# A change to a kernel

A Trainium2 kernel in raw Bass. Each change is traced through the code before it is run; then its result is given, and at the end why.

## The inputs

From the reference program:

~~~python
D_MODEL = 1024
BATCH = 1
SEQ = 512
DEPTH = 1
GRID_W = 64
CTX_LEN = 256
HEAD_DIM = 64
BRANCH_W = 256
N_BRANCH = 4
A_HQ = 4
A_HKV = 2
C_HQ = 4
C_HKV = 2
WINDOW = 128
Q_BLOCK = 128
F_GROUPS = 4
F_GROUP_W = 64
G_HEADS = 4
G_DK = 64
G_DV = 64
G_CHUNK = 32
N_EXPERTS = 16
N_GROUPS = 4
EXPERTS_PER_GROUP = N_EXPERTS // N_GROUPS
TOP_K = 2
D_EXPERT = 256
ROPE_THETA = 10000.0
EPS = 1e-6
MOD_CHUNKS = 6
IN_WIDTHS = (
    A_HQ * HEAD_DIM, A_HKV * HEAD_DIM, A_HKV * HEAD_DIM,
    F_GROUPS * F_GROUP_W,
    C_HQ * HEAD_DIM, C_HKV * HEAD_DIM, C_HKV * HEAD_DIM,
    G_HEADS * G_DK, G_HEADS * G_DK, G_HEADS * G_DK,
    G_HEADS * G_DV, G_HEADS * G_DV,
    N_BRANCH * D_MODEL,
)
IN_SPLITS = tuple(int(v) for v in np.cumsum(IN_WIDTHS)[:-1])
IN_COLS = int(sum(IN_WIDTHS))
kernel_name = 'hybrid_gated_branch_dit_trunk'
_drawn_inputs = setup_inputs
def setup_inputs(seed: int = 0) -> dict:
    key = jax.random.key(seed)
    ks = jax.random.split(key, 24)
    f32 = jnp.float32
    def nrm(k, shape, fan_in, gain=1.0):
        return jax.random.normal(k, shape, f32) * (gain * fan_in ** -0.5)
    def gain_vec(k, shape):
        return 1.0 + 0.05 * jax.random.normal(k, shape, f32)
    return {
        'x': jax.random.normal(ks[0], (BATCH, SEQ, D_MODEL), f32),
        'c': jax.random.normal(ks[1], (BATCH, D_MODEL), f32),
        'ctx': jax.random.normal(ks[2], (BATCH, CTX_LEN, D_MODEL), f32),
        'c_ctx': jax.random.normal(ks[3], (D_MODEL,), f32),
        'mod_w': nrm(ks[4], (DEPTH, D_MODEL, MOD_CHUNKS * D_MODEL), D_MODEL, 0.5),
        'mod_b': 0.01 * jax.random.normal(ks[5], (DEPTH, MOD_CHUNKS * D_MODEL), f32),
        'norm1_g': gain_vec(ks[6], (DEPTH, D_MODEL)),
        'norm2_g': gain_vec(ks[7], (DEPTH, D_MODEL)),
        'w_in': nrm(ks[8], (DEPTH, D_MODEL, IN_COLS), D_MODEL),
        'qnorm_a': gain_vec(ks[9], (DEPTH, HEAD_DIM)),
        'knorm_a': gain_vec(ks[10], (DEPTH, HEAD_DIM)),
        'qnorm_c': gain_vec(ks[11], (DEPTH, HEAD_DIM)),
        'knorm_c': gain_vec(ks[12], (DEPTH, HEAD_DIM)),
        'sink_c': 0.5 * jax.random.normal(ks[13], (DEPTH, C_HQ), f32),
        'hgrn_lb_logits': 0.5 * jax.random.normal(ks[14], (2, DEPTH, G_HEADS * G_DK), f32),
        'hgrn_onorm_g': gain_vec(ks[15], (DEPTH, G_DV)),
        'w_branch': nrm(ks[16], (DEPTH, N_BRANCH, BRANCH_W, D_MODEL), BRANCH_W),
        'w_out': nrm(ks[17], (DEPTH, D_MODEL, D_MODEL), D_MODEL),
        'router_w': nrm(ks[18], (D_MODEL, N_EXPERTS), D_MODEL),
        'router_b': 0.01 * jax.random.normal(ks[19], (N_EXPERTS,), f32),
        'moe_w1': nrm(ks[20], (DEPTH, N_EXPERTS, D_MODEL, D_EXPERT), D_MODEL),
        'moe_w3': nrm(ks[21], (DEPTH, N_EXPERTS, D_MODEL, D_EXPERT), D_MODEL),
        'moe_w2': nrm(ks[22], (DEPTH, N_EXPERTS, D_EXPERT, D_MODEL), D_EXPERT),
    }
def setup_inputs(seed=0):
    import zlib
    import numpy as np
    out = dict(_drawn_inputs(seed))
    spreads = {}
    factors = {'ctx': 3.568,
     'qnorm_a': 7.944,
     'knorm_a': 8.0,
     'qnorm_c': 7.936,
     'knorm_c': 7.038,
     'sink_c': 8.0,
     'hgrn_onorm_g': 4.815}
    for name, (base, spread) in spreads.items():
        noise = np.random.default_rng([zlib.crc32(name.encode()), seed]).standard_normal(out[name].shape)
        drawn = base * np.exp(spread * noise) if base else spread * noise
        out[name] = jnp.asarray(drawn.astype(out[name].dtype))
    for name, factor in factors.items():
        out[name] = (out[name] * factor).astype(out[name].dtype)
    return out
~~~

## The kernel

This version passes the check below. Parts that the changes do not touch are left out, as marked.

~~~python
from contextlib import ExitStack
import numpy as np
import concourse.bass as bass
from concourse import mybir
ALU = mybir.AluOpType
ACT = mybir.ActivationFunctionType
AX = mybir.AxisListType
F32 = mybir.dt.float32
P = 128
D = 1024
KD = D // P
SEQ, CTX = 512, 256
XT, CT = SEQ // P, CTX // P
NT = XT + CT
HD = 64
BW = 256
# ... lines 17 to 25 left out
CW = 512
RING = 3
GRID_W = 64
TABLE = ["ident", "tri_fw", "tri_bw", "rem_fw", "rem_bw", "win_prev", "win_next", "before", "ones", "iota"]
IND = len(TABLE) * P
LOW = IND + NCH
DFT = LOW + 16
TOK = DFT + 256
EOFF = TOK + 2 * XT
# ... lines 35 to 41 stand in the diff
GATE_ORDER = [3, 1, 0, 2]
def proj_groups():
    out = []
    for n, load in enumerate(LOADS):
        if load[0] != "in":
            continue
        c = load[1]
# ... lines 49 to 70 left out
def build(nc, A, out):
    ctx = ExitStack()
    with ctx:
# ... lines 74 to 82 left out
        cond = sb("cond", [P, KD, 2])
# ... lines 84 to 102 left out
        arena = sb("arena", [P, 49152])
        def region(at, *shape):
            n = int(np.prod(shape))
            v = arena[:, at:at + n]
            if len(shape) == 1:
                return v
            names = "abcd"[:len(shape)]
            return v.rearrange(f"p ({' '.join(names)}) -> p {' '.join(names)}", **dict(zip(names, shape)))
        SLOT = (KD + 2) * CW
        R_RING, R_HT, R_HC, R1 = 0, 15360, 19456, 21504
        R_YT, R_QK, R_V, R_G = 27648, 31744, 36352, 37888
        ring = region(R_RING, RING, KD + 2, CW)
        hT = region(R_HT, KD, SEQ)
        hcT = region(R_HC, KD, CTX)
        xin = region(R1, NT, D)
        yT = region(R_YT, NB, 2, SEQ)
        fuT = yT[:, 1]
        qk = region(R_QK, NT, 12, HD)
        v = region(R_V, NT, BW)
        gf = region(R_G, NT, 512)
        kout = gf
        gv = region(R_G + 3072, NT, BW)
        qinT = region(R_G + 4608, XT, 4, P)
        H = region(R_G + 6656, 4, 18, HD)
        kinT = region(R_HC, XT, 4, P)
        gq = region(R_YT, XT, BW)
        gg = region(R_YT + 2048, XT, BW)
        yG = gg
        hf, hlog, hrem, hcum, hncum = (region(R1 + a * 512, 512) for a in range(5))
        hk = region(R1 + 2560, 2, 512)
        egate = region(R1 + 3584, XT, BW)
        lb, omlb = region(R1 + 4608, 512), region(R1 + 5120, 512)
        Vexp = region(R1, 2, 4, NCH, HD)
        attT = region(R1 + 2048, 2, 2, 2, P)
        osb = region(R1 + 3072, 4, HD)
        osq = region(R1 + 3328, 4, HD)
        mrow = region(R_YT, 4, CW)
        macc = region(R_YT + 3072, 2, CW)
# ... lines 141 to 151 left out
        th = region(R_HC, 2, SEQ)
        gtmp = region(R_HC + 1024, 2, SEQ)
# ... lines 154 to 170 left out
        at1 = [R_G, 0, SLOT, 2 * SLOT]
        w13 = [region(a, 2, KD, FE) for a in at1]
        w2 = [[region(a, D), region(b, D)] for a, b in
              ((R_G + 2 * WE, R_G + 2 * WE + D), (R1 + 2048, R1 + 3072), (2 * WE, SLOT + 2 * WE), (2 * SLOT + 2 * WE, R_V))]
        rt = region(R_HC, 2048)
        ps = ctx.enter_context(nc.psum_tensor("ps", [P, 8, 512], F32))
# ... lines 177 to 182 left out
        ring_in = [sem(f"ring_in{i}") for i in range(RING)]
        ring_used = [sem(f"ring_used{i}") for i in range(RING)]
        mrow_mm, mrow_ready, mrowT = sem("mrow_mm"), sem("mrow_ready"), sem("mrowT")
        macc_ready, macc_mm = sem("macc_ready"), sem("macc_mm")
        dft_in, wb_in, xr_in, out_done = sem("dft_in"), sem("wb_in"), sem("xr_in"), sem("out_done")
        moe_in = [sem(f"moe_in{q}") for q in range(4)]
        rowsT, cols_ready, econd_ready, cond_ready = sem("rowsT"), sem("cols_ready"), sem("econd_ready"), sem("cond_ready")
        a1_ready, ssq_done, xn_done = sem("a1_ready"), sem("ssq_done"), sem("xn_done")
        xT_done, cT_done, hT_x, hT_c = sem("xT_done"), sem("cT_done"), sem("hT_x"), sem("hT_c")
        pj_mm, pj_done, qk_zero = sem("pj_mm"), sem("pj_done"), sem("qk_zero")
        lb_zero, lb_exp, dve_step, act_step, pool_step = sem("lb_zero"), sem("lb_exp"), sem("dve_step"), sem("act_step"), sem("pool_step")
        f_ready, log_ready, cum_done, ex_ready, kq_ready = sem("f_ready"), sem("log_ready"), sem("cum_done"), sem("ex_ready"), sem("kq_ready")
        qkinT_done, qinT_ready, kinT_ready, hgrn1_done = sem("qkinT_done"), sem("qinT_ready"), sem("kinT_ready"), sem("hgrn1_done")
        vexp_ready, kv_done, state_step = sem("vexp_ready"), sem("kv_done"), sem("state_step")
        att_done, attm_ready, o_done, o_read, yG_ready = sem("att_done"), sem("attm_ready"), sem("o_done"), sem("o_read"), sem("yG_ready")
# ... lines 198 to 203 left out
        silu_q = sem("silu_q")
# ... lines 205 to 225 left out
        def last_group(chunk):
            return max(g for g, x in enumerate(groups) if x[1] == chunk) + 1
        def ring_value(n):
            return sum(32 if LOADS[m][0] == "gate" else 16 for m in range(n % RING, n + 1, RING))
        def used_value(n):
            return n // RING + 1
        gates = gate_steps()
        fill = fillers()
# ... lines 234 to 240 stand in the diff
            with eng.If(n > 0):
                with eng.Fori(1, n + 1) as r:
                    body(r)
        def over_experts(eng, body):
            body(0, 0)
            with eng.Fori(0, NE // 4 - 1) as i:
                for o in range(1, 5):
# ... lines 248 to 258 left out
        def _(sp):
# ... lines 260 to 262 left out
            def load(n):
                if n >= RING:
                    sp.wait_ge(ring_used[n % RING], used_value(n - RING))
                what, c = LOADS[n][0], LOADS[n][1]
                dst, ready = ring[:, n % RING, 0:KD, :], ring_in[n % RING]
                if what == "gate":
                    half = LOADS[n][2]
                    at = GATE0 + c * D + half * CW
                    sp.dma_start(dst, wi[:, :, at:at + CW]).then_inc(ready, 16)
                    sp.dma_start(ring[:, n % RING, KD:KD + 2, :],
                                 A["w_branch"][0, c].rearrange("(k p) n -> p k n", p=P)[:, :, half * CW:(half + 1) * CW]).then_inc(ready, 16)
                else:
                    src = {"mod": mw, "in": wi, "out": wo}[what]
                    sp.dma_start(dst, src[:, :, c * CW:(c + 1) * CW]).then_inc(ready, 16)
# ... lines 277 to 326 left out
            sp.wait_ge(ring_used[(N_OUT - 1) % RING], used_value(N_OUT - 1))
# ... lines 328 to 331 left out
            for n in range(N_OUT, N_LOADS):
                sp.wait_ge(ring_used[n % RING], used_value(n))
# ... lines 334 to 349 left out
        def _(pe):
            def mm(o, l, r, start, stop):
                return nc.tensor.matmul(o, l, r, start=start, stop=stop, skip_group_check=True)
# ... lines 353 to 357 left out
            pe.wait_ge(cond_ready, 1)
            for n in range(4):
                pe.wait_ge(ring_in[n % RING], ring_value(n))
                for k in range(KD):
                    last = mm(ps[0:2, 4 + n, :], cond[:, k, :], ring[:, n % RING, k, :], k == 0, k == KD - 1)
                last.then_inc(mrow_mm, 1)
                pe.wait_ge(mrow_mm, n + 1)
                nc.tensor.sem_inc(ring_used[n % RING], 1)
# ... lines 366 to 370 left out
            def mod_sum(m):
                pe.wait_ge(macc_ready, m + 1)
                for j in range(4):
                    last = mm(ps[:, 5, 4 * m + j:4 * m + j + 1], mod_acc(m)[:, j * P:(j + 1) * P], const("ones")[:, 0:1], True, True)
                last.then_inc(macc_mm, 1)
# ... lines 376 to 388 left out
            def proj(g):
                n, c, kind, t = groups[g]
                slot = n % RING
                pe.wait_ge(ring_in[slot], ring_value(n))
                if g >= 2:
                    pe.wait_ge(pj_done, g - 1)
                bank = 6 + g % 2
                lo, hi = {0: (256, 512), 2: (0, 256), 4: (0, 256)}.get(c, (0, 512)) if t >= XT else {1: (256, 512)}.get(c, (0, 512))
                for k in range(KD):
                    w = ring[:, slot, k, :]
                    if kind == "feat":
                        last = mm(ps[:, bank, :], w[:, t * P:(t + 1) * P], hT[:, k, :], k == 0, k == KD - 1)
                    elif t >= XT:
                        last = mm(ps[:, bank, 0:hi - lo], hcT[:, k, (t - XT) * P:(t - XT + 1) * P], w[:, lo:hi], k == 0, k == KD - 1)
                    else:
                        last = mm(ps[:, bank, 0:hi - lo], hT[:, k, t * P:(t + 1) * P], w[:, lo:hi], k == 0, k == KD - 1)
                last.then_inc(pj_mm, 1)
                if g + 1 == len(groups) or groups[g + 1][0] != n:
                    pe.wait_ge(pj_mm, g + 1)
                    nc.tensor.sem_inc(ring_used[slot], 1)
            def log_sums(i):
# ... lines 410 to 413 left out
                mm(ps[:, 0, 0:256], const("rem_fw"), hlog[:, 0:256], True, True)
                mm(ps[:, 0, 256:512], const("rem_bw"), hlog[:, 256:512], True, True)
                if t < XT:
                    mm(ps[:, 1, 0:256], const("tri_fw"), hlog[:, 0:256], True, True)
                    mm(ps[:, 1, 256:512], const("tri_bw"), hlog[:, 256:512], True, True)
                for b in range(4):
                    last = mm(ps[:, 2, b * NCH:(b + 1) * NCH], hlog[:, b * P:(b + 1) * P], tab[:, IND:IND + NCH], True, True)
                last.then_inc(cum_done, 1)
            def turn_qk_in(i):
# ... lines 423 to 426 left out
                if t >= 1:
                    pe.wait_ge(qinT_ready, t)
                    pe.wait_ge(kinT_ready, t)
# ... lines 430 to 434 left out
            def chunk_kv(pos):
                if pos == 0:
                    pe.wait_ge(qinT_ready, XT)
                    pe.wait_ge(kinT_ready, XT)
                for d in range(2):
                    s = 2 * pos + d
                    t = (fw_tiles, bw_tiles)[d][pos]
                    pe.wait_ge(vexp_ready, s + 1)
                    if pos >= 1:
                        pe.wait_ge(state_step, 16 * pos)
                    for h in range(4):
                        r, pair = (h % 2) * HD, h // 2
                        last = mm(ps[r:r + HD, 3 + d, pair * 256:(pair + 1) * 256],
                                  kout[:, t, d * 256 + h * HD:d * 256 + (h + 1) * HD],
                                  Vexp[:, s % 2, h].rearrange("p j e -> p (j e)"), True, True)
                    last.then_inc(kv_done, 1)
            def chunk_att(t):
                if t >= 1:
                    pe.wait_ge(attm_ready, t)
                for d in range(2):
                    for h in range(4):
                        r, pair = (h % 2) * HD, h // 2
                        at = d * 256 + pair * P
                        last = mm(ps[:, h % 2, at:at + P], kinT[r:r + HD, t, 2 * d + pair, :],
                                  qinT[r:r + HD, t, 2 * d + pair, :], True, True)
                last.then_inc(att_done, 1)
            def chunk_out(t):
                if t == 0:
                    pe.wait_ge(state_step, 16 * (NT - 1) + 12)
                pe.wait_ge(attm_ready, t + 1)
                if t >= 1:
                    pe.wait_ge(o_read, t)
                for h in range(4):
                    par, pair = h % 2, h // 2
                    r = par * HD
                    bank, at = 2 + par, pair * HD
                    vh = gv[:, t, h * HD:(h + 1) * HD]
                    for d in range(2):
                        mm(ps[:, bank, at:at + HD], attT[:, par, d, pair, :], vh, d == 0, False)
                    for d in range(2):
                        for j in range(NCH):
                            slot = 4 * t + j + 1 if d == 0 else 16 - (4 * t + j)
                            last = mm(ps[j * CH:(j + 1) * CH, bank, at:at + HD],
                                      qinT[r:r + HD, t, 2 * d + pair, j * CH:(j + 1) * CH],
                                      H[r:r + HD, 2 * d + pair, slot, :], False, d == 1)
                last.then_inc(o_done, 1)
            def gate_part(g, part):
                b, half, j, n = gates[g]
                bank, flight = gate_bank(g)
                at = j * P
                if part == 0:
                    pe.wait_ge(ring_in[n % RING], ring_value(n))
                    if g >= flight:
                        pe.wait_ge(th_ready, g - flight + 1)
                for k in range(4 * part, 4 * part + 4):
                    last = mm(ps[:, bank, :], ring[:, n % RING, k, at:at + P], hT[:, k, :], k == 0, k == KD - 1)
# ... lines 491 to 494 left out
                for k in range(2):
                    last = mm(ps[:, bank + 1, :], ring[:, n % RING, KD + k, at:at + P], yT[:, b, k, :], k == 0, k == 1)
                last.then_inc(gate_mm, 1)
                if j == 3:
                    pe.wait_ge(gate_mm, g + 1)
                    nc.tensor.sem_inc(ring_used[n % RING], 1)
            def gate(g):
                gate_part(g, 0)
                gate_part(g, 1)
            def turn_y(j, bank):
                y, ft = (yG, yA, yC)[j // 2], j % 2
                for t in range(XT):
                    last = turn(ps[:, bank, t * P:(t + 1) * P], y[:, t, ft * P:(ft + 1) * P])
# ... lines 508 to 539 stand in the diff
                for ft in range(2):
                    last = mm(ps[:, 2 + 2 * (t % 2), ft * 256:(ft + 1) * 256], fuT[:, ft, t * P:(t + 1) * P],
                              tab[:, DFT:DFT + 256], True, True)
                last.then_inc(fgc_done, 1)
            pe.wait_ge(gcs_ready, XT)
            pe.wait_ge(dft_in, 16)
            for ft in range(2):
                for s in range(XT):
                    for c in range(2):
                        last = mm(ps[:, 2 + 2 * ft, :], gcs[:, s, ft * 256 + c * P:ft * 256 + (c + 1) * P],
                                  dftL[:, c, s, :], s == 0 and c == 0, s == XT - 1 and c == 1)
# ... lines 551 to 558 stand in the diff
            pairs = [0, 2, 6, 8, 4, 10]
            for j in range(7):
                if j >= 2:
                    pe.wait_ge(qkT_ready, j - 1)
                for t in range(XT):
                    if j < 6:
                        src = qk[:, t, pairs[j]:pairs[j] + 2, :]
# ... lines 566 to 569 left out
            def scores(u):
                br, h, t = units[u]
                par, pair, kk = h // 2, (h % 2) + (2 if br else 0), 1 if br else 0
# ... lines 573 to 577 left out
                q = qT[r:r + HD, pair, t * P:(t + 1) * P]
                if br == 0:
                    mm(S[:, 0:512], q, kT[r:r + HD, kk, 0:512], True, True)
                    last = mm(S[:, 512:768], q, kT[r:r + HD, kk, 512:768], True, True)
                else:
                    tiles, _ = unit_keys(br, t)
                    mm(S[:, 256:512], q, kT[r:r + HD, kk, 512:768], True, True)
                    for i, kt in enumerate(tiles[2:]):
                        at = 512 + i * P
                        if kt != t:
                            mm(S[:, at:at + P], ident, const("win_prev" if kt < t else "win_next"), True, False)
                        last = mm(S[:, at:at + P], q, kT[r:r + HD, kk, kt * P:(kt + 1) * P], kt == t, True)
# ... lines 590 to 597 left out
            def probs_v(u):
# ... lines 599 to 604 left out
                at = (P if br else 0) + (h // 2) * HD
                for i, kt in enumerate(tiles):
                    last = mm(ps[:, 4, 0:HD], PT[:, u % 2, i * P:(i + 1) * P], v[:, kt, at:at + HD],
# ... lines 608 to 628 left out
            for g in range(16, 32):
                if g in (20, 24):
                    pe.wait_ge(mcast_ready, (g - 20) // 4 + 1)
                    for k in range(KD):
                        last = mm(ps[:, 4 + k // 4, (k % 4) * P:(k % 4 + 1) * P], mcast[:, k, :], ident, True, True)
# ... lines 634 to 637 left out
            for half in range(2):
                n = N_OUT + half
                pe.wait_ge(ring_in[n % RING], ring_value(n))
                for t in range(XT):
# ... lines 642 to 644 left out
                    for k in range(KD):
                        last = mm(ps[:, m % 2, :], merged[:, k, t * P:(t + 1) * P], ring[:, n % RING, k, :], k == 0, k == KD - 1)
                    last.then_inc(wo_mm, 1)
                pe.wait_ge(wo_mm, XT * (half + 1))
                nc.tensor.sem_inc(ring_used[n % RING], 1)
# ... lines 650 to 657 left out
            for t in range(XT):
                for k in range(KD):
                    last = mm(ps[:, 4, t * NE:(t + 1) * NE], h2T[:, k, t * P:(t + 1) * P], rw[:, k, :], k == 0, k == KD - 1)
# ... lines 661 to 663 left out
            for t in range(XT + 1):
                for s_ in range(min(t, XT - 1) + 1):
                    last = mm(ps[:, 5, t * NE:(t + 1) * NE], const("before") if s_ == t else const("ones"), sel[:, s_, :],
                              s_ == 0, s_ == min(t, XT - 1))
            last.then_inc(pos_mm, 1)
            def experts(r):
# ... lines 670 to 673 left out
                for e in range(NE):
                    pe.wait_ge(pick_ready, NE * r + (e + 1))
                    for t in range(XT):
                        last = mm(ps[:, 3, 2 * e:2 * e + 2], pick[:, e % PICKS, t, :], tokb[:, 2 * t:2 * t + 2], t == 0, t == XT - 1)
# ... lines 678 to 683 left out
                def outputs(i, o):
                    pe.wait_ge(aT_ready, nth(r, i, o))
                    pe.wait_ge(ys_done, nth(r, i, o))
                    for half in range(2):
                        for f in range(2):
                            last = mm(ps[:, 4 + 2 * (o % 2) + half, :], aT[:, f, :], w2[o % 4][f][:, half * 512:(half + 1) * 512],
                                      f == 0, f == 1)
                    last.then_inc(y_mm, 1)
                def step(i, o):
# ... lines 693 to 695 left out
                    for k in range(KD):
                        last = mm(ps[:, 2, :].rearrange("p (w f) -> p w f", w=2), hgT[:, k, :], w13[o % 4][:, :, k, :],
# ... lines 698 to 713 left out
        def _(act):
# ... lines 715 to 733 left out
            def take(g):
                n, c, kind, t = groups[g]
                act.wait_ge(pj_mm, g + 1)
                B = ps[:, 6 + g % 2, :]
                heads = lambda a, b: B[:, a:b].rearrange("p (h e) -> p h e", e=HD)
                def queries(first):
                    return copy(qk[:, t, first:first + 4, :].rearrange("p (a b) e -> p b a e", a=2),
                                B[:, 0:256].rearrange("p (b a e) -> p b a e", b=2, a=2))
                if c == 3:
                    last = A_(gf[:, t, :], B, ACT.Exp, scale=-1.0)
                elif c == 2:
                    if t < XT:
                        copy(gq[:, t], B[:, 256:512])
                        A_(egate[:, t], B[:, 256:512], ACT.Exp, scale=-1.0)
                    copy(qk[:, t, 10:12, :], heads(0, 128))
                    last = copy(v[:, t, 128:256], B[:, 128:256])
                elif c == 4:
                    if t < XT:
                        copy(gg[:, t], B[:, 256:512])
                        act.wait_ge(silu_q, 1)
                        A_(egate[:, t], B[:, 256:512], ACT.Exp, scale=-1.0)
                    last = copy(gv[:, t], B[:, 0:256])
                elif c == 0:
                    if t < XT:
                        queries(0)
                        copy(qk[:, t, 4:6, :], heads(256, 384))
                        last = copy(v[:, t, 0:128], B[:, 384:512])
                    else:
                        copy(qk[:, t, 4:6, :], heads(0, 128))
                        last = copy(v[:, t, 0:128], B[:, 128:256])
                elif kind == "feat":
                    last = copy(fuT[:, t, :], B)
                else:
                    last = queries(6)
                last.then_inc(pj_done, 1)
# ... lines 769 to 779 left out
                    act.wait_ge(qkinT_done, t)
                A_(hrem, ps[:, 0, :], ACT.Exp)
                last = A_(edec[:, t].rearrange("p a b -> p (a b)"), ps[:, 2, 0:16], ACT.Exp)
                if t < XT:
                    A_(hcum, ps[:, 1, :], ACT.Exp)
                    last = A_(hncum, ps[:, 1, :], ACT.Exp, scale=-1.0)
                last.then_inc(ex_ready, 1)
# ... lines 787 to 804 stand in the diff
                copy(yT[:, (3, 0, 2)[j // 2], j % 2, :], ps[:, bank, :]).then_inc(yT_ready, 1)
            def tanh(g):
                act.wait_ge(gate_mm, g + 1)
                if g >= 2:
                    act.wait_ge(gm_ready, g - 1)
                A_(th[:, g % 2, :], ps[:, gate_bank(g)[0], :], ACT.Tanh, scale=0.5).then_inc(th_ready, 1)
            for j in range(2):
# ... lines 812 to 904 left out
        def _(dve):
            V = nc.vector
            steps = [0]
            def link(ins):
                steps[0] += 1
                ins.then_inc(dve_step, 1)
                dve.wait_ge(dve_step, steps[0])
            roots = [0]
            def rsqrt(o, i, inv):
                V.tensor_scalar(o, i, inv, EPS, ALU.mult, ALU.add).then_inc(root_ask, 1)
# ... lines 915 to 920 left out
            link(V.tensor_scalar(econd[:, :], econd[:, :], 1.0, None, ALU.add))
            link(V.reciprocal(econd[:, :], econd[:, :]))
            V.tensor_tensor(cond[:, :, :].rearrange("p k s -> p s k"), econd[:, :].rearrange("p (s k) -> p s k", s=2),
                            cols[:, 0:16].rearrange("p (s k) -> p s k", s=2), ALU.mult).then_inc(cond_ready, 1)
# ... lines 925 to 930 left out
            link(V.tensor_tensor(modc[:, 0:16, :], ps[:, 1, 0:32].rearrange("p (c s) -> p c s", s=2),
                                 cols[:, 16:32].unsqueeze(2).broadcast_to([P, 16, 2]), ALU.add))
            V.scalar_tensor_tensor(A1[:, :, :], modc[:, 8:16, :], 1.0, cols[:, 64:72].unsqueeze(2).broadcast_to([P, KD, 2]),
                                   ALU.add, ALU.mult).then_inc(a1_ready, 1)
            dve.wait_ge(a1_ready, 1)
            for k in range(KD):
                dve.wait_ge(cT_done, k + 1)
                V.tensor_scalar(hcT[:, k, :], ps[:, 4 + k % 2, 0:256], A1[:, k, 1:2], modc[:, k, 1:2], ALU.mult, ALU.add).then_inc(hT_c, 1)
            dve.wait_ge(small_in, 160)
            V.tensor_tensor(omlb, lb, lb, ALU.subtract).then_inc(lb_zero, 1)
            for a, b, i in ((0, 4, 0), (4, 6, 1), (6, 10, 2), (10, 12, 3)):
                V.tensor_copy(gain12[:, a:b, :], gain4[:, i:i + 1, :].broadcast_to([P, b - a, HD]))
            dve.wait_ge(lb_exp, 1)
            link(V.reciprocal(lb, omlb))
            link(V.tensor_tensor(omlb, omlb, lb, ALU.mult))
            link(V.tensor_tensor(lb, omlb, omlb, ALU.subtract))
            link(V.tensor_scalar(omlb, lb, -1.0, 1.0, ALU.mult, ALU.add))
            def silu_of(x, e, groups_done):
                dve.wait_ge(pj_done, groups_done)
# ... lines 950 to 975 stand in the diff
                link(V.reciprocal(hf, hf))
                link(V.tensor_tensor(hf, hf, omlb, ALU.mult))
                V.tensor_tensor(hf, hf, lb, ALU.add).then_inc(f_ready, 1)
# ... lines 979 to 990 stand in the diff
                    V.tensor_tensor(hcum.rearrange("p (d n) -> p d n", d=2), hcum.rearrange("p (d n) -> p d n", d=2),
                                    gq[:, t:t + 1, :].broadcast_to([P, 2, BW]), ALU.mult)
                    last = V.tensor_tensor(hncum, hk[:, i % 2], hncum, ALU.mult)
                last.then_inc(kq_ready, 1)
# ... lines 995 to 1006 stand in the diff
                    if i == NT * NCH - 1:
                        break
                    for d in range(2):
                        t = (fw_tiles, bw_tiles)[d][pos]
                        j = c if d == 0 else NCH - 1 - c
                        for pair in range(2):
                            if n >= 4:
                                dve.wait_ge(state_step, n - 3)
                            V.scalar_tensor_tensor(H[:, 2 * d + pair, state_slot(i + 1), :],
                                                   H[:, 2 * d + pair, state_slot(i), :],
                                                   edec[:, t, 2 * d + pair, j:j + 1],
                                                   ps[:, 3 + d, pair * 256 + j * HD:pair * 256 + (j + 1) * HD],
                                                   ALU.mult, ALU.add).then_inc(state_step, 1)
                            n += 1
            for t in range(XT):
                dve.wait_ge(att_done, t + 1)
                for par in range(2):
                    for d in range(2):
                        last = V.tensor_tensor(attT[:, par, d], ps[:, par, d * 256:(d + 1) * 256].rearrange("p (a c) -> p a c", a=2),
                                               const("tri_bw" if d else "tri_fw").unsqueeze(1).broadcast_to([P, 2, P]), ALU.mult)
# ... lines 1027 to 1032 left out
                link(V.tensor_reduce(stat[:, 24:28], osq, AX.X, ALU.add))
                rsqrt(stat[:, 24:28], stat[:, 24:28], 1.0 / HD)
                link(V.tensor_tensor(osb, osb, stat[:, 24:28].unsqueeze(2).broadcast_to([P, 4, HD]), ALU.mult))
                link(V.tensor_tensor(osb, osb, onorm[:, :].unsqueeze(1).broadcast_to([P, 4, HD]), ALU.mult))
                V.tensor_tensor(yG[:, t], osb.rearrange("p a e -> p (a e)"), gg[:, t], ALU.mult).then_inc(yG_ready, 1)
            def gated(g):
# ... lines 1039 to 1042 left out
                V.scalar_tensor_tensor(merged[:, half * 4 + j, :] if g < 8 else gtmp[:, g % 2, :], th[:, g % 2, :], 1.0,
                                       ps[:, gate_bank(g)[0] + 1, :], ALU.add, ALU.mult).then_inc(gm_ready, 1)
            dve.wait_ge(yG_ready, XT)
            for t in range(8):
                if t < NT:
                    X = qk[:, t]
                    sq = nsq.rearrange("p (h e) -> p h e", e=HD)
                    link(V.tensor_tensor(sq, X, X, ALU.mult))
                    link(V.tensor_reduce(stat[:, 40:52], sq, AX.X, ALU.add))
                    rsqrt(stat[:, 40:52], stat[:, 40:52], 1.0 / HD)
# ... lines 1053 to 1060 stand in the diff
                dve.wait_ge(pt_mm, u + 1)
                if u >= 2:
                    dve.wait_ge(pv_done, u - 1)
                if w > 512:
                    V.tensor_copy(PT[:, u % 2, 512:w], ps[:, 2 * (u % 2) + 1, 0:w - 512]).then_inc(pt_dve, 1)
                else:
                    V.sem_inc(pt_dve, 1)
            def normalise(u):
# ... lines 1069 to 1071 left out
                if br:
                    link(V.tensor_tensor(stat[:, b3 + 1:b3 + 2], stat[:, b3 + 1:b3 + 2], stat[:, b3 + 2:b3 + 3], ALU.add))
# ... lines 1074 to 1101 left out
            dve.wait_ge(macc_mm, 8)
            link(V.tensor_tensor(modc[:, 16:48, 0:1], ps[:, 5, 0:32].unsqueeze(2), cols[:, 32:64].unsqueeze(2), ALU.add))
            link(V.scalar_tensor_tensor(A2[:, :], modc[:, 32:40, 0], 1.0, cols[:, 72:80], ALU.add, ALU.mult))
            dve.wait_ge(yT_ready, 6)
            V.tensor_scalar(mcast, modc[:, 16:24, 0:1].broadcast_to([P, KD, P]), 0.5, None, ALU.mult).then_inc(mcast_ready, 1)
            for g in range(16, 32):
                if g == 22:
                    dve.wait_ge(mbc_mm, 1)
                    dve.wait_ge(mbc_ready, 1)
                    V.tensor_copy(mcast, modc[:, 40:48, 0:1].broadcast_to([P, KD, P])).then_inc(mcast_ready, 1)
                gated(g)
            dve.wait_ge(xr_in, 16)
            for m in range(2 * XT):
# ... lines 1115 to 1119 left out
                link(V.tensor_tensor(gtmp[:, m % 2, :], ps[:, m % 2, :], m2bc[:, cut], ALU.mult))
                V.tensor_tensor(xr[:, t, cut], xr[:, t, cut], gtmp[:, m % 2, :], ALU.add).then_inc(wo_add, 1)
# ... lines 1122 to 1125 left out
            def rank(o, x, n, work):
                g, eqm = (rt[:, work + a * 256:work + a * 256 + n * 16].rearrange("p (n e j) -> p n e j", e=4, j=4) for a in range(2))
                xj = x.unsqueeze(2).broadcast_to([P, n, 4, 4])
                xe = x.unsqueeze(3).broadcast_to([P, n, 4, 4])
                low = tab[:, LOW:LOW + 16].rearrange("p (e j) -> p e j", e=4).unsqueeze(1).broadcast_to([P, n, 4, 4])
# ... lines 1131 to 1133 left out
                link(V.tensor_tensor(g, g, eqm, ALU.add))
                link(V.tensor_reduce(o, g, AX.X, ALU.add))
# ... lines 1136 to 1138 left out
            link(V.tensor_scalar(sc, sc, 1.0, None, ALU.add))
            link(V.reciprocal(sc, sc))
            link(V.tensor_tensor(bi.rearrange("p (t e) -> p t e", t=XT), sc.rearrange("p (t e) -> p t e", t=XT),
                                 rbias[:, :].unsqueeze(1).broadcast_to([P, XT, NE]), ALU.add))
# ... lines 1143 to 1146 left out
            link(V.tensor_reduce(gs, g16(bi), AX.X, ALU.add))
            rank(g16(gr), g16(gs), 4, 512)
            link(V.tensor_scalar(gr, gr, 0.5, None, ALU.is_lt))
            link(V.tensor_tensor(g16(sel), g16(sel), gr.unsqueeze(2).broadcast_to([P, 16, 4]), ALU.mult))
            link(V.tensor_tensor(sc, sc, sel, ALU.mult))
            link(V.tensor_reduce(rt[:, 224:228], sc.rearrange("p (t e) -> p t e", t=XT), AX.X, ALU.add))
            link(V.reciprocal(rt[:, 228:232], rt[:, 224:228]))
            link(V.tensor_tensor(gate[:, :, :], sc.rearrange("p (t e) -> p t e", t=XT),
                                 rt[:, 228:232].unsqueeze(2).broadcast_to([P, XT, NE]), ALU.mult))
            dve.wait_ge(dve_step, steps[0])
            V.sem_inc(gate_ready, 1)
            tE = lambda a: a.rearrange("p (t e) -> p t e", t=XT)
            over_e = lambda a: a.unsqueeze(2).broadcast_to([P, XT, NE])
# ... lines 1160 to 1163 left out
            eoff = tab[:, EOFF:EOFF + NE].unsqueeze(1).broadcast_to([P, XT, NE])
            link(V.tensor_scalar(tE(sv), eoff, 1.0, None, ALU.add))
# ... lines 1166 to 1168 left out
            for to, val in ((place, tE(ps[:, 5, 0:64])), (base, eoff), (wt, gate[:, :, :])):
                link(V.tensor_tensor(tE(eqs), tE(eqm), val, ALU.mult))
                link(V.tensor_reduce(to[:, :, 1], tE(eqs), AX.X, ALU.add))
                link(V.tensor_tensor(tE(eqs), tE(sel), val, ALU.mult))
                link(V.tensor_reduce(to[:, :, 0], tE(eqs), AX.X, ALU.add))
                link(V.tensor_tensor(to[:, :, 0], to[:, :, 0], to[:, :, 1], ALU.subtract))
            link(V.scalar_tensor_tensor(posm, ps[:, 5, 0:64], 1.0, sel, ALU.add, ALU.mult))
            link(V.tensor_scalar(posm, posm, -1.0, None, ALU.add))
# ... lines 1177 to 1179 left out
            link(V.tensor_reduce(nmax[:, 0:1], nmax[:, 1:4], AX.X, ALU.add))
            V.tensor_copy(extra[:, :], nmax[:, 0:1]).then_inc(route_ready, 1)
            dve.wait_ge(xs_done, 16)
            V.sem_inc(ys_done, 2)
            V.sem_inc(ys_out[0], 16)
            V.sem_inc(ys_out[1], 16)
            tok_sum = rt[:, 600:604]
            V.tensor_copy(tokb[:, :], tab[:, TOK:TOK + 2 * XT]).then_inc(tokb_ready, 1)
            def experts(r):
                if not isinstance(r, int):
# ... lines 1190 to 1192 left out
                    V.tensor_scalar(posm, posm, -float(CAP), None, ALU.add).then_inc(shift_done, 1)
                    V.tensor_scalar(place, place, -float(CAP), None, ALU.add).then_inc(shift_done, 1)
                    dve.wait_ge(shift_done, 2 * r)
                for e in range(NE):
                    if e >= PICKS or not isinstance(r, int):
                        dve.wait_ge(pick_mm, NE * r + (e + 1 - PICKS))
                    V.tensor_tensor(pick[:, e % PICKS], const("iota").unsqueeze(1).broadcast_to([P, XT, P]),
                                    tE(posm)[:, :, e:e + 1].broadcast_to([P, XT, P]), ALU.is_equal).then_inc(pick_ready, 1)
                    if e % 4 == 3:
                        dve.wait_ge(pick_mm, NE * r + (e + 1))
                        V.tensor_reduce(tok_sum, ps[:, 3, 2 * (e - 3):2 * (e + 1)].rearrange("p (e c) -> p e c", c=2),
                                        AX.X, ALU.add).then_inc(tok_step, 1)
# ... lines 1205 to 1212 left out
                V.tensor_tensor(slot_of[:, :, :], cut_, base, ALU.add).then_inc(slot_step, 1)
                def modulate(i, o):
                    dve.wait_ge(hg_mm, nth(r, i, o))
                    for k in range(KD // 2, KD):
                        last = V.tensor_scalar(hgT[:, k, :], ps[:, 1, (k - 4) * P:(k - 3) * P], A2[:, k:k + 1],
                                               modc[:, 3 * KD + k, 0:1], ALU.mult, ALU.add)
# ... lines 1219 to 1236 left out
                for t in range(XT):
                    dve.wait_ge(yg_in[t % 2], 64 * r + 32 * (t // 2 + 1))
                    for c in range(2):
                        V.scalar_tensor_tensor(xr[:, t], yg[:, t % 2, c], win[:, t, c:c + 1], xr[:, t], ALU.mult, ALU.add).then_inc(add_done, 1)
# ... lines 1241 to 1243 left out
            V.sem_inc(res_ready, 1)
        @block.gpsimd
        def _(pool):
            G = nc.gpsimd
            steps = [0]
            def link(ins):
                steps[0] += 1
                ins.then_inc(pool_step, 1)
                pool.wait_ge(pool_step, steps[0])
            roots = [0]
            def root(o):
                roots[0] += 1
                pool.wait_ge(root_ask, roots[0])
                G.tensor_tensor(o, o, mhalf[:, 0:o.shape[1]], ALU.pow).then_inc(root_done, 1)
            link(G.memset(mhalf[:, :], -0.5))
# ... lines 1259 to 1264 stand in the diff
            pool.wait_ge(pj_done, last_group(4))
            for s in range(2 * NT):
                t = (fw_tiles, bw_tiles)[s % 2][s // 2]
                if s >= 2:
                    pool.wait_ge(kv_done, s - 1)
# ... lines 1270 to 1277 stand in the diff
                if t >= XT:
                    continue
                pool.wait_ge(qk_norm, t + 1)
                x1, x2 = qk[:, t, :, 0:32], qk[:, t, :, 32:64]
                co = rope[:, t, 0:1, :].broadcast_to([P, 12, 32])
                si = rope[:, t, 1:2, :].broadcast_to([P, 12, 32])
                G.tensor_tensor(rtmp[:, 0], x1, co, ALU.mult)
                G.tensor_tensor(rtmp[:, 1], x2, si, ALU.mult)
                G.tensor_tensor(rtmp[:, 2], x1, si, ALU.mult)
                link(G.tensor_tensor(rtmp[:, 3], x2, co, ALU.mult))
                G.tensor_tensor(x1, rtmp[:, 0], rtmp[:, 1], ALU.subtract)
# ... lines 1289 to 1294 stand in the diff
                pool.wait_ge(gm_ready, g + 1)
                G.tensor_tensor(merged[:, ft, :], merged[:, ft, :], gtmp[:, g % 2, :], ALU.add).then_inc(merged_add, 1)
            root(stat[:, 32:36])
            pool.wait_ge(xs_done, 16)
            def experts(r):
                for e in range(NE):
                    pool.wait_ge(tok_ready, 4 * r + (e // 4 + 1))
                    if e >= 2 or not isinstance(r, int):
                        pool.wait_ge(hg_mm, NE * r + (e - 1))
                    G.sem_inc(gather_go, 1)
                    G.indirect_dma_start(hg[:, e % 2], None, xd, bass.IndirectOffsetOnAxis(ap=tok_of[:, e:e + 1], axis=0))\
# ... lines 1306 to 1308 left out
                for t in range(XT):
                    if t >= 2 or not isinstance(r, int):
                        pool.wait_ge(add_done, 2 * XT * r + 2 * (t - 1) if t >= 2 else 2 * XT * r)
                    G.sem_inc(gather_go, 1)
                    for c in range(2):
                        G.indirect_dma_start(yg[:, t % 2, c], None, ye, bass.IndirectOffsetOnAxis(ap=slot_of[:, t, c:c + 1], axis=0))\
# ... lines 1315 to 1320 left out
def shape_tables():
# ... lines 1322 to 1347 left out
    pos = np.arange(SEQ)
    freq = (np.float32(10000.0) ** (-np.arange(16, dtype=np.float32) / np.float32(16))).astype(np.float32)
    ang = np.concatenate([(pos // GRID_W).astype(np.float32)[:, None] * freq,
                          (pos % GRID_W).astype(np.float32)[:, None] * freq], axis=1)
# ... lines 1352 to 1368 left out
~~~

## The check

Each version is built for the chip and then run in the instruction-level simulator with its race detector on. The run must end, and the outputs must be finite and agree with the reference within bounds. A version can fail by a data race, a semaphore race, a deadlock, NaN or inf, wrong values, a read of memory that it has not written, or a refusal by the build. The simulator fills memory that was never written with NaN and refuses most reads of bytes that still belong to an earlier tile. The race detector takes semaphore waits and drains, with what follows from them, as order. Queue order serves between TensorE's matmuls and transposes, except in the row-tile case below; on another engine it does not order a compute instruction's write after an earlier compute instruction's read, whatever the distance. It also counts as data races, when nothing orders them, two engines on one PSUM bank and 32-partition quadrant, reads included; two matmuls from different row tiles of one tiling mode into one bank and quadrant; and two Pool instructions in which different Q7 cores both read or both write the same 16 partitions, the cores being counted from each operand's start partition. A wait on an engine's compute instruction covers its earlier compute instructions. Most reads of SBUF or PSUM bytes last written under another tensor's name are refused, padding included.

## Change 1, to the kernel above

~~~diff
--- before.py
+++ after.py
@@ -35,7 +35,7 @@
 TABW = EOFF + NE
 CAP = P
 LOADS = ([("mod", c) for c in range(4)]
-         + [("in", 3), ("mod", 4), ("in", 2), ("mod", 5), ("in", 0), ("mod", 6), ("in", 4), ("mod", 7), ("in", 1)]
+         + [("in", 3), ("mod", 4), ("in", 2), ("mod", 5), ("in", 4), ("mod", 6), ("in", 0), ("mod", 7), ("in", 1)]
          + [("mod", 8), ("mod", 9), ("gate", 3, 0), ("mod", 10), ("mod", 11), ("gate", 3, 1), ("gate", 1, 0), ("gate", 1, 1)]
          + [("gate", 0, 0), ("gate", 0, 1), ("gate", 2, 0), ("gate", 2, 1), ("out", 0), ("out", 1)])
 N_LOADS = len(LOADS)
@@ -234,7 +234,7 @@
         N_OUT = LOADS.index(("out", 0))
         mods_late = [n for n, x in enumerate(LOADS) if x[0] == "mod"][4:]
         def mod_acc(m):
-            return (macc if m < 6 else gtmp)[:, m % 2, :]
+            return (macc if m < 5 else gtmp)[:, m % 2, :]
         def extra_rounds(eng, body):
             eng.wait_ge(route_ready, 1)
             n = eng.value_load(extra[0:1, 0:1], min_val=0, max_val=3)
@@ -508,32 +508,37 @@
                 last.then_inc(yT_mm, 1)
             pe.wait_ge(hT_x, KD)
             pe.wait_ge(hT_c, KD)
-            for g in range(18):
+            for g in range(12):
                 proj(g)
-                if g in (9, 13, 17):
-                    mod_sum((g - 9) // 4)
+                if g == 9:
+                    mod_sum(0)
             for i in range(NT):
                 log_sums(i)
-                proj(18 + i)
+                proj(12 + i)
                 turn_qk_in(i)
-                if i == 4:
-                    mod_sum(3)
+                if i in (0, 4):
+                    mod_sum(1 + i // 4)
             for pos in range(NT):
-                proj(24 + pos)
+                proj(18 + pos)
                 chunk_kv(pos)
-                if pos in (2, 3):
-                    mod_sum(pos + 2)
             chunk_att(0)
             for t in range(XT):
+                if t < 3:
+                    proj(24 + 2 * t)
+                    proj(25 + 2 * t)
                 chunk_out(t)
                 if t + 1 < XT:
                     chunk_att(t + 1)
+                if t in (1, 3):
+                    mod_sum(3 + t // 2)
             pe.wait_ge(yG_ready, XT)
             for j in range(2):
                 turn_y(j, 2 + 2 * j)
             pe.wait_ge(yT_ready, 2)
             for g in range(4):
                 gate(g)
+                if g == 2:
+                    mod_sum(5)
             for t in range(XT):
                 if t >= 2:
                     pe.wait_ge(gcs_ready, t - 1)
@@ -551,8 +556,8 @@
                 last.then_inc(yF_done, 1)
             for g in range(4, 8):
                 gate(g)
-                if g >= 6:
-                    mod_sum(g)
+                if g in (5, 7):
+                    mod_sum(6 + g // 7)
             pe.wait_ge(rope_done, XT)
             pe.wait_ge(qk_norm, NT)
             pe.wait_ge(yF_ready, 2)
@@ -787,18 +792,18 @@
             act.wait_ge(qk_zero, 1)
             act.wait_ge(xT_done, KD)
             act.wait_ge(cT_done, KD)
-            for g in range(18):
+            for g in range(12):
                 take(g)
             log_f(0)
             for i, t in enumerate(order1):
                 exp_sums(i)
                 if i + 1 < NT:
                     log_f(i + 1)
-                take(18 + i)
+                take(12 + i)
                 if t < XT:
                     act.wait_ge(qkinT_done, t + 1)
                     copy(qinT[:, t].rearrange("p a b -> p (a b)"), ps[:, 3, :]).then_inc(qinT_ready, 1)
-            for g in range(24, 30):
+            for g in range(18, 30):
                 take(g)
             def take_y(j, bank):
                 act.wait_ge(yT_mm, j + 1)
@@ -950,26 +955,9 @@
                 link(V.tensor_scalar(e, e, 1.0, None, ALU.add))
                 link(V.reciprocal(e, e))
                 link(V.tensor_tensor(x, x, e, ALU.mult))
-            def mod_partial(m):
-                n = mods_late[m]
-                slot, acc = n % RING, mod_acc(m)
-                dve.wait_ge(ring_in[slot], ring_value(n))
-                if m >= 2:
-                    dve.wait_ge(macc_mm, m - 1)
-                link(V.tensor_scalar(acc, ring[:, slot, 0, :], cond[:, 0, 0:1], None, ALU.mult))
-                for k in range(1, KD):
-                    last = V.scalar_tensor_tensor(acc, ring[:, slot, k, :], cond[:, k, 0:1], acc, ALU.mult, ALU.add)
-                    if k < KD - 1:
-                        link(last)
-                last.then_inc(macc_ready, 1)
-                dve.wait_ge(macc_ready, m + 1)
-                V.sem_inc(ring_used[slot], 1)
-            mod_partial(0)
-            mod_partial(1)
-            silu_of(gq, egate, last_group(2))
-            V.sem_inc(silu_q, 1)
             def forget(i):
                 t = order1[i]
+                dve.wait_ge(pj_done, i + 1)
                 if i >= 1:
                     dve.wait_ge(log_ready, i)
                 link(V.tensor_scalar(hf, gf[:, t, :], 1.0, None, ALU.add))
@@ -979,12 +967,11 @@
                 dve.wait_ge(f_ready, i + 1)
                 link(V.tensor_scalar(hk[:, i % 2], hf, -1.0, 1.0, ALU.mult, ALU.add))
             forget(0)
-            mod_partial(2)
+            silu_of(gq, egate, last_group(2))
+            V.sem_inc(silu_q, 1)
             for i, t in enumerate(order1):
                 if i + 1 < NT:
                     forget(i + 1)
-                if i == 3:
-                    mod_partial(3)
                 dve.wait_ge(ex_ready, i + 1)
                 last = V.tensor_tensor(kout[:, t, :], hk[:, i % 2], hrem, ALU.mult)
                 if t < XT:
@@ -995,12 +982,11 @@
                 if t < XT:
                     dve.wait_ge(qkinT_done, t + 1)
                     V.tensor_copy(kinT[:, t].rearrange("p a b -> p (a b)"), ps[:, 4, :]).then_inc(kinT_ready, 1)
-            mod_partial(4)
-            mod_partial(5)
-            silu_of(gg, egate, last_group(4))
             link(V.memset(H[:, :, 0, :], 0.0))
             n = 0
             for pos in range(NT):
+                if pos == 3:
+                    silu_of(gg, egate, last_group(4))
                 dve.wait_ge(kv_done, 2 * pos + 2)
                 for c in range(NCH):
                     i = pos * NCH + c
@@ -1053,8 +1039,6 @@
                     link(V.tensor_tensor(X, X, stat[:, 40:52].unsqueeze(2).broadcast_to([P, 12, HD]), ALU.mult))
                     V.tensor_tensor(X, X, gain12[:, :, :], ALU.mult).then_inc(qk_norm, 1)
                 gated(t)
-                if t in (2, 4):
-                    mod_partial(5 + t // 2)
             def pt_copy(u):
                 br, h, t = units[u]
                 w = len(unit_keys(br, t)[0]) * P
@@ -1259,6 +1243,22 @@
             link(G.memset(qk[:, XT:NT, 0:4, :], 0.0))
             G.memset(qk[:, XT:NT, 6:10, :], 0.0).then_inc(qk_zero, 1)
             root(stat[:, 0:NT])
+            def mod_partial(m):
+                n = mods_late[m]
+                slot, acc = n % RING, mod_acc(m)
+                pool.wait_ge(cond_ready, 1)
+                pool.wait_ge(ring_in[slot], ring_value(n))
+                if m >= 2:
+                    pool.wait_ge(macc_mm, m - 1)
+                w = ring[:, slot, 0:KD, :]
+                link(G.tensor_tensor(w, w, cond[:, :, 0:1].broadcast_to([P, KD, CW]), ALU.mult))
+                link(G.tensor_tensor(w[:, 0:4], w[:, 0:4], w[:, 4:8], ALU.add))
+                link(G.tensor_tensor(w[:, 0:2], w[:, 0:2], w[:, 2:4], ALU.add))
+                G.tensor_tensor(acc, w[:, 0], w[:, 1], ALU.add).then_inc(macc_ready, 1)
+                pool.wait_ge(macc_ready, m + 1)
+                G.sem_inc(ring_used[slot], 1)
+            for m in range(3):
+                mod_partial(m)
             pool.wait_ge(table_in, 16)
             pool.wait_ge(kq_ready, NT)
             pool.wait_ge(qkinT_done, XT)
@@ -1270,8 +1270,13 @@
                 G.tensor_tensor(Vexp[:, s % 2], gv[:, t].rearrange("p (h e) -> p h e", h=4).unsqueeze(2).broadcast_to([P, 4, NCH, HD]),
                                 tab[:, IND:IND + NCH].unsqueeze(1).unsqueeze(3).broadcast_to([P, 4, NCH, HD]),
                                 ALU.mult).then_inc(vexp_ready, 1)
+            mod_partial(3)
             for t in range(XT):
                 root(stat[:, 24:28])
+                if t == 1:
+                    mod_partial(4)
+            pool.wait_ge(att_done, XT)
+            mod_partial(5)
             pool.wait_ge(small_in, 160)
             for t in range(NT):
                 root(stat[:, 40:52])
@@ -1289,6 +1294,8 @@
                 last = G.tensor_tensor(x2, rtmp[:, 2], rtmp[:, 3], ALU.add)
                 last.then_inc(rope_done, 1)
                 pool.wait_ge(rope_done, t + 1)
+                if t in (1, 3):
+                    mod_partial(6 + t // 2)
             for g in range(8, 32):
                 b, half, j, n = gates[g]
                 ft = half * 4 + j
~~~

### Trace

1. The hunks in order.
- `LOADS`: ("in", 4) and ("in", 0) change places, so the ring order of the projections is c = 3, 2, 4, 0, 1.
- `mod_acc`: m = 5 moves from `macc[:, 1]` to `gtmp[:, 1]`.
- PE: `proj` calls are redistributed (0..11, 12+i, 18+pos, then 24..29 between the `chunk_out`s). `mod_sum` calls move; they use PSUM bank 5, `macc_ready` and `macc_mm`.
- ACT: `take` is redistributed to match (12 first, then 12+i, then 18..29).
- DVE: `mod_partial` is removed, `forget` gains `pj_done >= i + 1`, and both `silu_of` calls move.
- Pool: a new `mod_partial` multiplies in the ring slot, tree-adds, and signals `macc_ready` and `ring_used`. It is called for m = 0..2, 3, 4, 5, 6, 7.

2. Load numbers. 4 = in3, 5 = mod4, 6 = in2, 7 = mod5, 8 = in4, 9 = mod6, 10 = in0, 11 = mod7, 12 = in1, 13 = mod8, 14 = mod9, 15 = gate, 16 and 17 = mod10 and mod11, 18 = gate. The late mods are n = 5, 7, 9, 11, 13, 14, 16, 17. Each of the c = 3, 2, 4, 0 loads feeds `gf`, `gq`/`v`, `gv` or `v` over NT = 6 tiles. The old loops (18, then 18+i, then 24+pos) agree with six groups per load. The new groups are therefore 0–5 c=3, 6–11 c=2, 12–17 c=4, 18–23 c=0, 24–29 c=1. The body of `proj_groups` is left out, but the groups of one load must be contiguous, because `if g + 1 == len(groups) or groups[g + 1][0] != n` releases the slot once.

3. Does the ring stall early? Load 7 follows the release of n=4 after proj 5. Load 8 needs the release of n=5 by Pool's `mod_partial(0)`, which waits only for `cond_ready` and its load. `mod_partial(2)` waits `macc_mm >= 1`, given by `mod_sum(0)` at g = 9, and load 9, which follows the release of n=6 after proj 11. PE's `mod_sum(1)` at i=0 needs `macc_ready >= 2`, and `mod_sum(2)` at i=4 needs 3. All three are produced before Pool reaches `kq_ready`. No cycle here.

4. Does `silu_q` deadlock? `take(12..17)` with t < XT waits `silu_q >= 1`. DVE gives it after `forget(0)` and `pj_done >= 12`, and ACT has taken 0..11 before that. It closes. `egate` sits at R1+3584..4608; `Vexp`, `attT`, `osb` and `osq` end at R1+3584. So the late `silu_of(gg, ...)` at pos 3 still finds its exponentials, and `pj_done >= 18` is reachable.

5. Later mods. `mod_partial(3)` (n=11, slot 2) needs n=8, released after proj 17. `mod_partial(4)` (n=13, slot 1) needs n=10, released after proj 23. `mod_sum(3)` comes at t=1 and `mod_sum(4)` at t=3. Pool serves root t=1 before `mod_partial(4)`, and that root needs `chunk_out(1)`, issued before `mod_sum(3)`. `mod_partial(5)` needs `att_done >= 4` and `macc_mm >= 4`. For m = 6 and 7 the waits are `macc_mm >= 5` and `>= 6`; `mod_sum(5)` is at gate g=2, before `mod_sum(6)` at g=5. `qk_norm` 4 needs only gated 0..2. No cycle shows.

6. `macc` against `yT`: `macc` is R_YT+3072..4096, exactly `yT[:, 3]`. ACT writes it after `yT_mm`, which PE gives after `mod_sum(4)`. Mod 5 has moved to `gtmp[:, 1]` = R_HC+1536..2048, which is `kinT` tile 3. PE's `chunk_att` reads of it are covered by `pool.wait_ge(att_done, XT)`. Ordered.

7. R_HC has a third tenant: `hcT = region(R_HC, KD, CTX)`, 2048 columns, the same as `kinT = region(R_HC, XT, 4, P)`. Who reads `hcT`, and how late? `proj` with `t >= XT`: `hcT[:, k, (t - XT) * P:...]`. For c=0 the context slice is `{0: (256, 512), ...}`, and `take` stores it in `qk[:, t, 4:6]` and `v[:, t, 0:128]`. Before the change, c=0 was finished within `range(18)`, ahead of every `kinT` write. c=1 has no context tile.

8. Now c=0 is groups 18..23, issued as `proj(18 + pos)` after the whole i loop. In that loop DVE runs `dve.wait_ge(qkinT_done, t + 1)` and `V.tensor_copy(kinT[:, t]...)` for t = 0..3. `turn_qk_in` for t=3 itself has `pe.wait_ge(kinT_ready, t)`, so `kinT` 0..2 have landed for certain by then. They cover columns 0..1535, which is `hcT` k = 0..5. The context projections of c=0 then multiply transposed HGRN keys in place of the context activations. Both are in `arena`, so no other tensor's name is involved and the values are finite, but the context keys and values of branch A are wrong.

9. Is the last part ordered? `kinT[:, 3]` is columns 1536..2047, `hcT` k = 6 and 7. DVE writes it after `qkinT_done >= 4`, signalled by the last `turn_qk_in`. PE goes straight on to `proj(18)`, whose waits are the ring load and `pj_done >= 17`. ACT gives 17 in `take(16)` at i=4, which says nothing of DVE's copy at i=5. `kinT_ready >= XT` is awaited only in `chunk_kv(0)`, after `proj(18)`. If `proj(18)` is a context tile, its read of k = 6, 7 and the DVE write are unordered in both directions.

10. Is `proj(18)` a context tile? The lines giving tile order are left out. The passing version bounds it: c=4 was interleaved as `proj(18 + i)` with `turn_qk_in(i)`, and its context groups read `hcT` too. They had to precede the first `kinT` write, so context tiles come early in that load, and `order1` has them before tile 0. If all loads share this order, group 18 is tile 4 or 5. If c=0 instead had its context tiles after its x tiles, the reads would follow `kinT_ready >= 4` and only the wrong values of step 8 would remain.

11. `forget(i)` reads `gf[:, order1[i]]` under `pj_done >= i + 1`. For `forget(0)` this is sound only if group 0 is tile `order1[0]`, while the later ones come after `silu_of`'s wait for `pj_done >= 12`; the deciding lines are left out. Context first in both would close it.

12. Pool operands: `w` and `cond` are SBUF fp32, no PSUM. Each dependent step is linked, and PE reads `acc` behind `macc_ready`. Legal.

13. Weighing. The moved c=0 projections read `hcT` after `kinT` has taken its bytes. That gives wrong context keys and values on any tile order. With context tiles first it also gives an unordered DVE write against PE's reads of columns 1536..2047, which the race detector would meet during the run, before any comparison. The forecast is a data race, with wrong values as the runner-up.

Verdict before the run: it fails with a data race (chance of passing: 4 in 100).

### Result

The version failed with a data race.

~~~text
RaceCondition: Single-core race (core 0)
WRITE(arena) without proper synchronization with prior op READ(arena) which is PE instruction #336, but this WRITE is only synchronized with PE instructions through #329.
Prior Instruction I-778 :  PE Matmult out=[dt.float32@ps_set+3072:[[4096, 128], [1, 256]]] in=[dt.float32@arena_set+8448:[[49152, 128], [1, 256]], dt.float32@arena_set+20992:[[49152, 128], [1, 128]]] start_tensor_calc=False stop_tensor_calc=False tile_size=(128, 128) tile_position=(0, 0) 
Current Instruction I-4404 : DVE TensorCopy wait:S[qkinT_done]>=4 out=[dt.float32@arena_set+20992:[[49152, 128], [1, 512]]] in=[dt.float32@ps_set+2048:[[4096, 128], [1, 512]]]  update:S[kinT_ready]++1
~~~

## Trying a fix

Step 9 found it. `arena+20992` is column 1536 of R_HC: `hcT` k = 6 for tile 4, read into bank 6 by `proj(18)` as PE #336, and also `kinT[:, 3]`, written by DVE behind `qkinT_done>=4`, which covers PE only through #329. Both c=0 context projections, groups 18 and 19, must precede the first `kinT` copy.

~~~diff
--- before.py
+++ after.py
@@ -515,10 +515,13 @@
             for i in range(NT):
                 log_sums(i)
-                proj(12 + i)
+                if i < 2:
+                    for g in range(12 + 4 * i, 16 + 4 * i):
+                        proj(g)
                 turn_qk_in(i)
                 if i in (0, 4):
                     mod_sum(1 + i // 4)
             for pos in range(NT):
-                proj(18 + pos)
+                if pos >= 2:
+                    proj(18 + pos)
                 chunk_kv(pos)
             chunk_att(0)
@@ -800,9 +803,11 @@
                 if i + 1 < NT:
                     log_f(i + 1)
-                take(12 + i)
+                if i < 2:
+                    for g in range(12 + 4 * i, 16 + 4 * i):
+                        take(g)
                 if t < XT:
                     act.wait_ge(qkinT_done, t + 1)
                     copy(qinT[:, t].rearrange("p a b -> p (a b)"), ps[:, 3, :]).then_inc(qinT_ready, 1)
-            for g in range(18, 30):
+            for g in range(20, 30):
                 take(g)
             def take_y(j, bank):
~~~

Groups 12 to 19 now run at i = 0 and 1, before PE turns tile 0, so `qkinT_done>=1` covers every `hcT` read and the values stay right. ACT takes the same groups in the same order. `proj(18)` needs load 10, behind Pool's release of load 7, which needs no later PE work. The risks are left-out waits between the loads in SP, and a fault in the moved Pool or DVE work that the race hid. Chance of passing: 77 in 100.

The patched version passed the check.

The pass bears out the cause: with groups 12 to 19 issued at i = 0 and 1, the race is gone and the outputs agree, so the wrong values of step 8 are gone too. The patched version was not run on a chip. The patch cures the fault and keeps the Pool work. It gives up the projections at i = 2 to 5 and those beside `chunk_kv(0)` and `chunk_kv(1)`: groups 12 to 19 now run at i = 0 and 1, four at each. That context tiles come first rests on left-out lines, though the first message fits it.

## Why change 1 failed

The rule that decides the case is the check's: a wait on an engine's compute instruction covers its earlier compute instructions, and no later ones. Before the change, c = 0 was finished within `range(18)`, and the context groups of c = 4 ran ahead of the first turn of an x tile. Each wait on `qkinT_done` before a `kinT` copy therefore covered all reads of `hcT`.

By the code a chip is harmed too (not run): `kinT` tiles 0..2 have certainly replaced `hcT` k = 0..5 before group 18 reads them.

The trace in hindsight. The forecast was right. Steps 7 to 9 decided it and hold. Step 10 rested on left-out lines for the tile order; the message fits its first case, context tiles first. The second fault, the wrong values of step 8, was not reached by the first run. The patched version does not have it, because both context projections of c = 0 now precede the first `kinT` copy. The `order1` doubt in step 11 is not named by the message, and the patched version passes without changing the lines of `forget`.

To carry over. When a change delays a projection or other read of an arena region, list every name laid over those columns. Then check that every write of a later tenant to those columns is ordered after the moved read, not merely after the instructions that used to follow it, and that no such write was meant to come before the read.
